# A change to a kernel

A Trainium2 kernel in raw Bass. Each change is traced through the code before it is run; then its result is given, and at the end why.

## The inputs

From the reference program:

~~~python
D_MODEL = 2048
BATCH = 1
SEQ = 256
DEPTH = 1
N_META = 16
SB_HEADS = 8
SB_HEAD_DIM = D_MODEL // 16
SB_WIDTH = SB_HEADS * SB_HEAD_DIM
POOL_WINDOWS = (2, 4, 8, 16)
POOL_GROUPS = len(POOL_WINDOWS)
POOL_WIDTH = D_MODEL // 2
POOL_GROUP_DIM = POOL_WIDTH // POOL_GROUPS
Q_BLOCK = 128
RMS_EPS = 1e-6
IN_SIZES = (SB_WIDTH, SB_WIDTH, SB_WIDTH, SB_WIDTH, POOL_WIDTH, POOL_WIDTH, D_MODEL, D_MODEL)
IN_COLS = sum(IN_SIZES)
CHUNK = 64
RET_HEADS = 8
RET_DK = D_MODEL // 16
RET_DV = D_MODEL // RET_HEADS
GDN_HEADS = 16
GDN_DK = D_MODEL // GDN_HEADS
GDN_DV = D_MODEL // GDN_HEADS
CONV_K = 4
XATTN_HEADS = 4
XATTN_DH = D_MODEL // XATTN_HEADS
MEM_TOKENS = 256
D_FF = 4 * D_MODEL
ROPE_THETA = 10000.0
NORM_EPS = 1e-6
GDN_QKV = 2 * GDN_HEADS * GDN_DK + GDN_HEADS * GDN_DV
IN_SPLITS = (RET_HEADS * RET_DK, RET_HEADS * RET_DK, RET_HEADS * RET_DV, RET_HEADS * RET_DV,
             GDN_QKV, GDN_HEADS, GDN_HEADS, GDN_HEADS * GDN_DV, D_MODEL, D_MODEL)
def setup_inputs(seed=0):
    out = dict(first_inputs(seed))
    for name, value in second_inputs(seed + 1).items():
        if name != "x":
            out[name + "_2"] = value
    return out
def setup_inputs(seed=0):
    import zlib
    import numpy as np
    out = dict(_drawn_inputs(seed))
    spreads = {}
    factors = {'norm_gain': 4.155,
     'norm_mix_g_2': 3.348,
     'ret_gn_g_2': 8.0,
     'gdn_norm_g_2': 8.0,
     'norm_x_g_2': 8.0,
     'norm_mem_g_2': 8.0,
     'norm_ffn_g_2': 13.912,
     'norm_final_g_2': 7.729}
    for name, (base, spread) in spreads.items():
        noise = np.random.default_rng([zlib.crc32(name.encode()), seed]).standard_normal(out[name].shape)
        drawn = base * np.exp(spread * noise) if base else spread * noise
        out[name] = jnp.asarray(drawn.astype(out[name].dtype))
    for name, factor in factors.items():
        out[name] = (out[name] * factor).astype(out[name].dtype)
    return out
~~~

## The kernel

This version passes the check below. Parts that the changes do not touch are left out, as marked.

~~~python
import numpy as np
import concourse.bass as bass
from concourse import mybir
ALU = mybir.AluOpType
ACT = mybir.ActivationFunctionType
F32 = mybir.dt.float32
F32R = mybir.dt.float32r
I32 = mybir.dt.int32
P = 128
D = 2048
NT = 16
T = 256
META = 16
L = T + META
UNIT = 2048
# ... lines 16 to 18 left out
    def add(tag, i, src, c0, nu=2, r0=0, kt=8, nc=256):
# ... lines 20 to 111 left out
def program(nc, A, dbg=None):
    PE, AC, DV, PO, SP = "tensor", "scalar", "vector", "gpsimd", "sync"
# ... lines 114 to 157 left out
    def place(off, shape, dt=F32, name=None):
        made[0] += 1
        return nc.alloc_sbuf_tensor_at(name or f"t{made[0]}", shape, dt, offset=off)
    def fixed(shape, dt=F32, name=None):
        n = 4
        for s in shape[1:]:
            n *= s
        off = at[0]
        at[0] = off + (n + 63) // 64 * 64
        assert at[0] <= end, (name, at[0] - end)
# ... lines 168 to 177 stand in the diff
    NTMP = 4
    tmps, tmps_r = [], []
    for i in range(NTMP):
        t, o = fixed([P, 512], F32, f"tmp{i}")
        tmps.append(t)
# ... lines 183 to 188 stand in the diff
            self.off = off
        def get(self, shape, dt=F32):
            n = 4
            for s in shape[1:]:
                n *= s
            o = self.off
# ... lines 195 to 204 stand in the diff
    held = set()
    def side():
        while True:
            turn["side"] += 1
            b = SIDE[turn["side"] % len(SIDE)]
            if b not in held:
                return b
    tfree = [None] * NTMP
    kept = set()
    def tmp(keep=False):
        while True:
            turn["tmp"] += 1
            i = turn["tmp"] % NTMP
            if i not in kept:
                break
        if keep:
            kept.add(i)
            assert len(kept) < NTMP
        return i, tmps[i]
    def give(i, t):
        kept.discard(i)
        tfree[i] = t
    def C(name):
        o, n = CON[name]
        return con[:, o:o + n]
# ... lines 230 to 232 left out
    def act(ts, out, in_, func, **kw):
        return op(AC, ts, lambda q: q.activation(out, in_, func, **kw))
    def tt(ts, out, a, b, o):
        return op(DV, ts, lambda q: q.tensor_tensor(out, a, b, o))
    def ts_(ts, out, a, s1, s2, o0, o1=None):
        if o1 is None:
            return op(DV, ts, lambda q: q.tensor_scalar(out, a, s1, None, o0))
        return op(DV, ts, lambda q: q.tensor_scalar(out, a, s1, s2, o0, o1))
    def stt(ts, out, a, s, b, o0, o1):
        return op(DV, ts, lambda q: q.scalar_tensor_tensor(out=out, in0=a, scalar=s, in1=b, op0=o0, op1=o1))
    def cp(ts, out, a):
        return op(DV, ts, lambda q: q.tensor_copy(out, a))
    def mm(ts, out, lhsT, rhs, start=True, stop=True, last=False):
        return op(PE, ts, lambda q: q.matmul(out, lhsT, rhs, start=start, stop=stop, skip_group_check=True), inc=last)
    def tr(ts, out, in_, ident=None, last=False):
# ... lines 248 to 256 left out
    for pi, (tag, idx, src, r0, c0, nu, kt, ncol) in enumerate(pairs()):
# ... lines 258 to 261 left out
    def load_to(n):
        while state["dma"] < min(n, len(units)):
            j = state["dma"]
            state["dma"] += 1
            _, _, kt, ncol = units[j]
            w = kt * ncol
            loaded[j] = dma(SP, [lo_done.get(j - RAW)], f"raw{j % RAW}", raw[j % RAW][:, 0:w], A["wall"][j, :, 0:w])
    def halves(j):
        _, _, kt, ncol = units[j]
        w = kt * ncol // 2
        return [slice(0, w), slice(w, 2 * w)]
    def hi_to(n):
        while state["hi"] < min(n, len(units)):
# ... lines 275 to 277 left out
            hi_done[j] = [act([loaded[j], used.get(j - SPL)], whi[j % SPL][:, c], raw[j % RAW][:, c], ACT.Copy) for c in halves(j)]
    def lo_to(n):
        while state["lo"] < min(n, 2 * len(units)):
            j, k = divmod(state["lo"], 2)
            state["lo"] += 1
            hi_to(j + 1)
            c = halves(j)[k]
            t = tt([hi_done[j][k], loaded[j]], wlo[j % SPL][:, c], raw[j % RAW][:, c], whi[j % SPL][:, c].bitcast(F32), ALU.subtract)
            lo_done.setdefault(j, []).append(t)
            if k == 1:
                load_to(j + 1 + RAW)
    def split_to(n):
        lo_to(2 * n)
    gens = []
    def slot():
        for g in list(gens):
            try:
                next(g)
            except StopIteration:
                gens.remove(g)
    def drain():
        while gens:
            slot()
    order = pairs()
    pos = [0]
    half = [False]
    def pair(kind, tag, H, evac):
# ... lines 305 to 312 stand in the diff
            split_to(j + SPL - 1)
            hi_to(j + SPL)
            s = j % SPL
            wh = whi[s][:, 0:kt * ncol].rearrange("p (t c) -> p t c", t=kt)
# ... lines 317 to 366 stand in the diff
        h = Bhi[:, i:i + 2, :].rearrange("p a b -> p (a b)")
        l = Blo[:, i:i + 2, :].rearrange("p a b -> p (a b)")
        t = split(ts, h, l, src)
        btok[i] = btok[i + 1] = t
        return t
    def to_A(i, src, ts):
        t = split(ts, Ahi[:, i * T:(i + 2) * T], Alo[:, i * T:(i + 2) * T], src)
        atok[i] = atok[i + 1] = t
# ... lines 375 to 378 left out
    def precise(ts, y, v, scale, eps, w):
        a = ts_([ts[0]], w, v, scale, eps, ALU.mult, ALU.add)
        b = tt([a, ts[1]], w, w, y, ALU.mult)
        b = stt([b], w, w, -0.5, y, ALU.mult, ALU.mult)
        return [a, stt([b], y, w, 1.5, y, ALU.add, ALU.mult)]
    class Norm:
        def __init__(self, acc, ts):
            self.acc, self.tok, self.ts = acc, None, ts
        def add(self, src, ts, gain=None):
            i, t = tmp()
            dst = t[:, :] if self.tok else self.acc[:, :]
            w = [ts, tfree[i]] if self.tok else [ts, self.ts]
# ... lines 391 to 394 left out
            if self.tok:
                a = tfree[i] = tt([a, self.tok], self.acc[:, :], self.acc[:, :], t[:, :], ALU.add)
            self.tok = a
        def fold(self):
            a = self.acc
            self.tok = tt([self.tok], a[:, 0:T], a[:, 0:T], a[:, T:2 * T], ALU.add)
# ... lines 401 to 420 left out
        atok[k] = stt([a], lo, src, gain, hi.bitcast(F32), ALU.mult, ALU.subtract)
# ... lines 422 to 424 left out
    qT = ar.get([P, 8, T])
    kT = ar.get([P, 8 * L + 112])
    v = ar.get([P, 3, 1024])
    Macc = ar.get([P, NT, T])
    Macc_end = ar.off
    spb = [ar.get([P, 416]) for _ in range(2)]
    ab = [ar.get([P, 416]) for _ in range(2)]
    r0 = ar.get([P, L])
    vst = place(Macc_end, [P, 2 * L + 112])
    ar2 = Arena(q0)
    hs = ar2.get([P, NT, L])
    ub = [ar2.get([P, L]) for _ in range(2)]
    pa = [ar2.get([P, 2, L]) for _ in range(2)]
# ... lines 438 to 440 left out
    ar3 = Arena(boff)
    acc0 = ar3.get([P, 2 * L])
    sq0 = [ar3.get([P, 2 * L]) for _ in range(2)]
    def load_hs(i):
        return dma(SP, [], f"hs{i}", hs[:, 4 * i:4 * i + 4, :], A["hsT"][:, 4 * i:4 * i + 4, :])
# ... lines 446 to 451 left out
    t_con = dma(SP, [], "con", con[:, :], A["con"])
    load_to(3)
    t_pw = dma(SP, [], "pw", poolw[:, :, :], A["poolw"])
    t_x = dma(SP, [], "x", X[:, :, :], A["xT"])
    for k in range(NT):
# ... lines 457 to 462 stand in the diff
        src = hs[:, 2 * j:2 * j + 2, :].rearrange("p a b -> p (a b)")
        if j == 0:
            last = act([t_hs[0]], acc0[:, :], src, ACT.Square)
        else:
            a = act([t_hs[j // 2], sqf[j % 2]], sq0[j % 2][:, :], src, ACT.Square)
            last = sqf[j % 2] = tt([a, last], acc0[:, :], acc0[:, :], sq0[j % 2][:, :], ALU.add)
    last = tt([last], acc0[:, 0:L], acc0[:, 0:L], acc0[:, L:2 * L], ALU.add)
    hs_done = now()
    def first_factor():
        b = side()
        t = mm([last, t_con], bank[b][:, 0:L], C("ones"), acc0[:, 0:L], last=True)
        v = bank[b][:, 0:L]
        a = rsqrt([t], r0[:, :], v, 1.0 / D, C("eps6"))
        bfree[b] = precise([[t, a], a], r0[:, :], v, 1.0 / D, 1e-6, acc0[:, L:2 * L])
# ... lines 477 to 484 stand in the diff
        t_r0.append(first_factor())
        t_first.extend(hs_done + now())
        yield
    t_first = []
# ... lines 489 to 491 left out
    def pool_group(g, u, ut):
# ... lines 493 to 497 left out
        while n < w:
# ... lines 499 to 501 left out
            for m in range(2):
                last = tt([st, utok["pa"][k % 2]], dst[:, m, lo:L], src(m)[:, lo:L], src(m)[:, lo - n:L - n], ALU.add)
# ... lines 504 to 508 left out
        for m in range(2):
            pooltok[2 * g + m] = stt([st, ut], pooled[:, 2 * g + m, :], src(m)[:, META:L], 1.0 / w, u(m)[:, META:L],
# ... lines 511 to 514 left out
    def ev_u(bs, t, j):
        c = [tt([t, ufree[0], t_first, t_r0], ub[m][:, :], bs[m][:, 0:L], r0[:, :], ALU.mult) for m in range(2)]
        ufree[0] = pool_group(j, lambda m: ub[m], c)
        return c
    for j in range(4):
        half[0] = j == 0
        pair("W", "u", HA("w"), ev_u)
    half[0] = False
    gptok = [None] * 8
# ... lines 524 to 530 stand in the diff
        gptok[2 * j] = gptok[2 * j + 1] = b
        return z
    for j in range(4):
        pair("T", "gp", HA("m"), ev_gp)
    def g_mix():
        for g in range(4):
            b = side()
            for m in range(2):
                for k in range(2):
                    t = mm([bfree[b], t_pw, pooltok[2 * g + k]], bank[b][:, m * T:(m + 1) * T],
                           poolw[:, 2 * g + k, m * 128:(m + 1) * 128], pooled[:, 2 * g + k, :],
                           start=m == 0 and k == 0, stop=k == 1, last=k == 1)
            i, x = tmp()
            for m in range(2):
                a = stt([t, gptok[2 * g + m], tfree[i]], x[:, m * T:(m + 1) * T], bank[b][:, m * T:(m + 1) * T],
                        V("pool_scale", 2 * g + m), gpool[:, 2 * g + m, :], ALU.mult, ALU.mult)
            bfree[b] = a
            tfree[i] = to_B(2 * g, x[:, :], [a, t_first])
            yield
        mixdone.extend(now())
    mixdone = []
# ... lines 552 to 558 stand in the diff
        for m in range(2):
            h = 2 * j + m
            ktok[h] = a = tt([t, t_first, t_pad, t_r0], kT[:, h * L:(h + 1) * L], bs[m][:, 0:L], r0[:, :], ALU.mult)
        return a
    vsfree = [None]
    def ev_v(bs, t, j):
        c = [tt([t, vsfree[0], t_pad2, t_r0], vst[:, m * L:(m + 1) * L], bs[m][:, 0:L], r0[:, :], ALU.mult) for m in range(2)]
        gens.append(g_v(j, c))
        return c
    def g_v(j, c):
        yield
        for m in range(2):
            b = side()
            for k in range(3):
                t = tr([c, bfree[b], t_con, t_pad2], bank[b][:, k * 128:(k + 1) * 128],
                       vst[:, m * L + k * 128:m * L + (k + 1) * 128], last=k == 2)
            h = 2 * j + m
            a = cp([t, mixdone], v[:, :, h * 128:(h + 1) * 128],
# ... lines 577 to 581 left out
    t_pad = op(PO, [t_first], lambda q: q.memset(kT[:, 8 * L:8 * L + 112], 0.0))
    for j in range(4):
        pair("T", "q", HA("m"), ev_q)
    for j in range(4):
        pair("W", "k", HA("w"), ev_k)
    drain()
    t_pad2 = op(PO, [mixdone], lambda q: q.memset(vst[:, 2 * L:2 * L + 112], 0.0))
    for j in range(4):
        pair("W", "v", HA("w"), ev_v)
# ... lines 591 to 595 left out
        for lo, n, b0 in ((0, 128, META), (256, 128, 0), (400, 16, 0)):
# ... lines 597 to 600 left out
    def g_att(h):
# ... lines 602 to 612 left out
        bfree[z] = t1
# ... lines 614 to 616 left out
        for k, (lo, hi, q) in enumerate(COLS):
            mm([bfree[e], t1], bank[e][:, lo:hi], kT[:, h * L + k * 128:h * L + (k + 1) * 128], qT[:, h, q:T],
               start=True, stop=False)
            for k2 in range(k, 3):
                lo2, hi2, q2 = COLS[k2]
                t = mm([], bank[e][:, lo + q2 - q:hi], C("ntri") if k2 == k else C("nones"), sp[:, lo2:hi2],
# ... lines 623 to 625 left out
        bfree[e] = t1
# ... lines 627 to 629 left out
        for k, (lo, hi, q) in enumerate(COLS):
            t = mm([bfree[o], t1, vtok[h], vtok[min(h + 1, 7)]], bank[o][:, q:T], v[:, k, h * 128:(h + 1) * 128],
                   a[:, lo:hi], start=k == 0, stop=k == 2, last=k == 2)
        afree[s] = t
        otok[h] = cp([t], qT[:, h, :], bank[o][:, 0:T])
        bfree[o] = otok[h]
        yield
    def g_heads():
        g = []
        h = 0
        while h < 8 or g:
# ... lines 641 to 643 left out
            for x in list(g):
                try:
                    next(x)
                except StopIteration:
# ... lines 648 to 661 stand in the diff
    def M2(j):
# ... lines 663 to 669 stand in the diff
        pair("T", "mp", HA("m"), ev_gate)
        pair("T", "pu", HB, ev_pu)
    drain()
    t_pu = now()
# ... lines 674 to 680 stand in the diff
               qT[:, 2 * j:2 * j + 2, :].rearrange("p a b -> p (a b)"), ALU.mult)
        tfree[i] = to_B(2 * j, x[:, :], [c, t_pu])
        return z
    for j in range(4):
# ... lines 685 to 691 stand in the diff
    for j in range(8):
        pair("T", "ma", HA("m"), ev_gate)
        if j == 7:
            h_read = [(PE, count[PE])]
            for k in range(7):
                to_A(2 * k, M2(k), [macc[k], h_read])
        pair("T", "au", HB, ev_au)
    to_A(14, M2(7), [macc[7], h_read])
    def X2(j):
        return X[:, 2 * j:2 * j + 2, :].rearrange("p a b -> p (a b)")
    xtok = [None] * 8
    late = []
    def ev_res(norm):
# ... lines 705 to 714 stand in the diff
            return xtok[j]
        return f
    xread = [t_x] * 8
    ar = Arena(boff)
    Macc2 = ar.get([P, NT, T])
# ... lines 720 to 727 left out
    ftok = ar.get([P, 2])
    fmem = ar.get([P, 2])
# ... lines 730 to 734 left out
    rqk = [[ar.get([P, 2, T]) for _ in range(2)] for _ in range(2)]
    rr = [ar.get([P, 2, T]) for _ in range(2)]
    rv = [ar.get([P, 2, 512]) for _ in range(2)]
    Gt = [ar.get([P, 4, T]) for _ in range(2)]
# ... lines 739 to 745 left out
    g12 = ar.get([P, NT])
    rs = place(st_at, [P, T])
    acc = [place(yn_at + 2048 * i, [P, 512]) for i in range(2)]
# ... lines 749 to 753 left out
    t_bar = now()
# ... lines 755 to 762 left out
    rb2 = rs2.unsqueeze(1).broadcast_to([P, 2, T])
# ... lines 764 to 766 left out
    def g_trig():
# ... lines 768 to 772 left out
        a = ts_([a, t_con], ang[:, :], ang[:, :], C("invf"), None, ALU.mult)
        b = ts_([a], nn[:, :], ang[:, :], 1.0 / (2 * PI), None, ALU.mult)
        b = ts_([b], nn[:, :], nn[:, :], MAGIC, None, ALU.add)
        b = ts_([b], nn[:, :], nn[:, :], MAGIC, None, ALU.subtract)
        yield
        for c in (C1, C2, C3):
            a = stt([a, b], ang[:, :], nn[:, :], -c, ang[:, :], ALU.mult, ALU.add)
        PI_IN = 3.1415925
        a = ts_([a], ang[:, :], ang[:, :], PI_IN, -PI_IN, ALU.min, ALU.max)
        t_sin = act([a, t_bar], sinb[:, :], ang[:, :], ACT.Sin)
        yield
        a = ts_([a, t_sin], ang[:, :], ang[:, :], PI / 2, None, ALU.add)
        b = ts_([a], nn[:, :], ang[:, :], PI, -2 * PI, ALU.is_gt, ALU.mult)
        a = tt([a, b], ang[:, :], ang[:, :], nn[:, :], ALU.add)
        a = ts_([a], ang[:, :], ang[:, :], PI_IN, -PI_IN, ALU.min, ALU.max)
# ... lines 788 to 798 left out
    both = Both()
    fac = {}
    def g_mem():
        fac["mem"] = nm.by_token(fmem[:, :], 1e-6, t_bar, gtm[:, 0, 0:2])
        yield
    def flush(norm):
        while late:
            k = late.pop(0)
# ... lines 807 to 813 stand in the diff
        if j == 4:
            nm.fold()
            gens.append(g_mem())
    drain()
    t_bar = now()
    a_read = [(PE, count[PE])]
    for k in range(NT):
        gained(k, T, X[:, k, :], g12[:, k:k + 1], [xtok[k // 2], t_g12, a_read])
        if k == 3:
            flush(both)
    def g_factors():
        for n in (n2, n1):
            n.fold()
        n2.tok = stt([n1.tok, n2.tok], acc[1][:, 0:T], acc[0][:, 0:T], 1e-6, acc[1][:, 0:T], ALU.mult, ALU.add)
        b = side()
        t2 = n2.sums(bank[b][:, 0:T], bfree[b])
        t2 = act([t2], rs2, bank[b][:, 0:T], ACT.Ln, scale=1.0 / D, bias=C("eps12"))
        t2 = act([t2], rs2, rs2, ACT.Exp, scale=-0.5)
        bfree[b] = precise([t2, t2], rs2, bank[b][:, 0:T], 1.0 / D, 1e-12, acc[1][:, T:2 * T])
        fac["mix"] = bfree[b][1]
        yield
        fac["tok"] = n2.by_token(ftok[:, :], 1e-12, [], gtm[:, 0, 0:2])
# ... lines 836 to 838 left out
        for k in range(NT):
            xtok[k // 2] = stt([atok[k], t_r], X[:, k, :], X[:, k, :], V("final_gain", k), rs[:, :], ALU.mult, ALU.mult)
            if k % 4 == 3:
                yield
        rprev["ST"] = xtok[7]
# ... lines 844 to 847 left out
    gt = {}
# ... lines 849 to 853 left out
    def g_gab(i, x, a):
        s = side()
        for k in range(2):
            t = tr([a, bfree[s], t_con], bank[s][:, 32 * k:32 * (k + 1)], x[0:32, k * 128:(k + 1) * 128], C("ident")[0:32, 0:32], last=k == 1)
        give(i, t)
# ... lines 859 to 861 left out
        a1 = tt([t, t_bar, t_vec], gtm[:, :, :], b[:, :, 0:16], dtb, ALU.add)
        a2 = act([t, t_bar, a1], beta[:, :, :], b[:, :, 16:32], ACT.Sigmoid)
# ... lines 864 to 866 left out
        a4 = act([t_vec, t_bar], ea[:, :], V("alog", 0, 16), ACT.Exp)
        a5 = stt([a3], gtm[:, :, :], gtm[:, :, :], 0.0, gtm2[:, :, :], ALU.max, ALU.add)
        gt["la"] = stt([a5, a4], la[:, :, :], gtm[:, :, :], -1.0, ea[:, :].unsqueeze(1).broadcast_to([P, 2, 16]),
                       ALU.mult, ALU.mult)
        gt["beta"] = a2
        bfree[s] = [a1, a2]
# ... lines 873 to 876 left out
        for k in range(2):
            mm([gt["la"], bfree[s], t_con], bank[s][:, k * 16:(k + 1) * 16], C("ltc"), la[:, k, :])
            t = mm([], bank[s][:, 32 + k * 16:32 + (k + 1) * 16], C("su"), la[:, k, :], last=k == 1)
        c = bank[s][:, 0:32].rearrange("p (t c) -> p t c", t=2)
        x1 = act([t], cum[:, :, :], c, ACT.Copy)
        x2 = act([t], e2[:, :, :], bank[s][:, 32:64].rearrange("p (t c) -> p t c", t=2), ACT.Exp)
        x3 = act([x1], bg[:, :, :], cum[:, :, :], ACT.Exp)
        x4 = tt([x3, gt["beta"]], bg[:, :, :], bg[:, :, :], beta[:, :, :], ALU.mult)
        bfree[s] = x2
        gt["cum"], gt["e2"], gt["bg"] = x1, x2, x4
        yield
    rtok = {}
# ... lines 889 to 895 stand in the diff
    def ev_rv(bs, t, i):
# ... lines 897 to 910 stand in the diff
        return z
# ... lines 912 to 918 stand in the diff
            gens.append(g_ret(h))
        return z
    def g_ret(h):
        c2 = cosb[:, :].unsqueeze(1).broadcast_to([P, 2, T])
        s2 = sinb[:, :].unsqueeze(1).broadcast_to([P, 2, T])
        rt = []
        for n in range(2):
            b = side()
            src = rqk[h % 2][n]
            t = mm([rtok[n, h], bfree[b], t_con], bank[b][:, :], C("rot"), src[:, :, :].rearrange("p a b -> p (a b)"), last=True)
            i, x = tmp()
            x3 = x[:, :].rearrange("p (a b) -> p a b", a=2)
            a1 = tt([t, trig["sin"], tfree[i]], x3, bank[b][:, :].rearrange("p (a b) -> p a b", a=2), s2, ALU.mult)
            bfree[b] = a1
            a2 = tt([rtok[n, h], trig["cos"], rprev["rr"], t_bar], rr[n][:, :, :], src[:, :, :], c2, ALU.mult)
            rfree[n, h] = [a2, t]
            a3 = tt([a1, a2], rr[n][:, :, :], rr[n][:, :, :], x3, ALU.add)
            tfree[i] = a3
# ... lines 937 to 939 left out
        for e in range(2):
            b = side()
            mm([rt, bfree[b]], bank[b][:, 0:256], rr[1][:, e, 0:128], rr[0][:, e, :])
            t = mm([], bank[b][:, 256:384], rr[1][:, e, 128:256], rr[0][:, e, 128:256], last=True)
# ... lines 944 to 948 left out
        w = [rtok["rv", h, 0], rtok["rv", h, 1]]
        V_ = rv[h % 2]
        bs = []
        for e in range(2):
            b = side()
            bs.append(b)
            cs = slice(e * 256, (e + 1) * 256)
# ... lines 956 to 1006 left out
    def block(where, shape=(P, 4, 128)):
        where.append(ar.off)
        return ar.get(list(shape))
    cst = block(kpos, (P, 2, T + 3))
    cacc = block(kpos, (P, 2, T))
    qkv = [block(kpos) for _ in range(3)]
    dM, dU, ecr = [block(kpos) for _ in range(3)]
    set0 = [block(vpos) for _ in range(6)]
    gz = [block(vpos, (P, 2, T))]
    kbg = block(vpos)
    set1_at = ar.off
    set1 = [ar.get([P, 4, 128]) for _ in range(6)]
# ... lines 1019 to 1023 left out
    gz.append(ar.get([P, 2, T]))
    elast = [ar.get([P, 4, 2]) for _ in range(2)]
    vn = place(Ahi_off + 4 * NT * T, [P, 2, 128])
    S = place(Alo_off + 4 * NT * T, [P, 2, 128])
    cacc_r = place(kpos[1], [P, 512], F32R)
    ones_r = place(con_off + 4 * CON["su"][0], [P, P], F32R)
    t_z = []
    gd = {}
    gfree = {}
# ... lines 1033 to 1035 left out
    def bc(name):
        return C(name).unsqueeze(1).broadcast_to([P, 4, 128])
    def ev_conv(n):
        def f(bs, t, h):
            nonlocal t_bar
            if not t_z:
                drain()
                dump("yr", Macc[:, :, :])
# ... lines 1044 to 1050 stand in the diff
    def g_conv(n, h, a):
        o = VEC["conv_w_2"][0] + (16 * n + 2 * h) * 4
        y = []
        for m in range(2):
            w = lambda k: vec[:, o + 4 * m + k:o + 4 * m + k + 1]
            b = ts_([a, gfree.get("cacc"), t_vec], cacc[:, m, :], cst[:, m, 0:T], w(0), None, ALU.mult)
            for k in range(1, 4):
                b = stt([b], cacc[:, m, :], cst[:, m, k:T + k], w(k), cacc[:, m, :], ALU.mult, ALU.add)
# ... lines 1059 to 1061 left out
        gfree["cst"] = b
        j, s = tmp(True)
        sgm = act([y, tfree[j]], s[:, :], f2(cacc), ACT.Sigmoid)
        yield
        if n == 2:
            z = tt([sgm, y, gfree.get(("qkv", 2))], f2(qkv[2]), f2(cacc), s[:, :], ALU.mult)
            gd["v", h] = z
            give(j, z)
            gfree["cacc"] = z
# ... lines 1071 to 1073 left out
        z = tt([sgm, y, gfree.get(("qkv", n))], x, f2(cacc), s[:, :], ALU.mult)
        sq = act([z], s[:, :], x, ACT.Square)
        hi = act([sq], cacc_r[:, :], s[:, :], ACT.Copy)
# ... lines 1077 to 1080 left out
        mm([hi, t_z, bfree[b]], bank[b][:, :], ones_r[:, :], cacc_r[:, :], start=True, stop=False)
        t = mm([lo], bank[b][:, :], ones_r[:, :], tmps_r[j][:, :], start=False, stop=True, last=True)
        gfree["cacc"] = t
        r = rsqrt([t], s[:, :], bank[b][:, :], 1.0, C("eps6"))
        bfree[b] = r
        yield
        y = stt([r, z], x, x, float(128 ** -0.5) if n == 0 else 1.0, s[:, :], ALU.mult, ALU.mult)
# ... lines 1088 to 1101 stand in the diff
    def g_gdn(h):
        s = h % 2
        hd = [2 * h, 2 * h, 2 * h + 1, 2 * h + 1]
        q_, k_, v_ = qkv
        col = lambda x: x[:, :, 2 * h:2 * h + 2].rearrange("p t h -> p h t").unsqueeze(3).broadcast_to([P, 2, 2, 128])
        four = lambda x: x.rearrange("p (a t) b -> p a t b", t=2)
        bk = lambda b: bank[b][:, :].rearrange("p (a b) -> p a b", a=4)
        old = gfree.get(("set", h - 2))
        b1 = side()
        for k in range(4):
            t1 = mm([gt["la"], bfree[b1], t_con], bank[b1][:, k * 128:(k + 1) * 128],
                    la[:, k % 2, hd[k]:hd[k] + 1].broadcast_to([P, 128]), C("ltc"), last=k == 3)
        b2 = side()
        for k in range(4):
            t2 = mm([gd["k", h], bfree[b2]], bank[b2][:, k * 128:(k + 1) * 128], k_[:, k, :], k_[:, k, :], last=k == 3)
        e = act([t1, gfree.get("ecr"), t_bar], f2(ecr), bank[b1][:, :], ACT.Exp)
        el = act([e, old, t_bar], elast[s][:, :, :], ecr[:, :, 63:128:64], ACT.Copy)
        a1 = tt([t1, e, gt["cum"], gfree.get("dM"), t_bar], four(dM[:, :, :]), col(cum), four(bk(b1)), ALU.subtract)
        bfree[b1] = [e, a1]
        a2 = ts_([a1, gfree.get("dU"), t_bar], f2(dU), f2(dM), 0.0, None, ALU.max)
        a3 = ts_([a2], f2(dM), f2(dM), 0.0, None, ALU.min)
# ... lines 1123 to 1127 left out
        for k in range(4):
            t3 = mm([gd["q", h], bfree[b3]], bank[b3][:, k * 128:(k + 1) * 128], k_[:, k, :], q_[:, k, :], last=k == 3)
        m = tt([a4, t2, old], Mn[s][:, :, :], bk(b2), dM[:, :, :], ALU.mult)
        gfree["dM"] = m
        held.discard(b2)
        bfree[b2] = m
        m = tt([m, t_con], Mn[s][:, :, :], Mn[s][:, :, :], bc("strict"), ALU.mult)
        m = tt([m, gt["beta"]], four(Mn[s][:, :, :]), four(Mn[s][:, :, :]), col(beta), ALU.mult)
        w = tt([t3, a5, old], qkt[s][:, :, :], bk(b3), dU[:, :, :], ALU.mult)
        gfree["dU"] = w
        bfree[b3] = w
# ... lines 1139 to 1146 left out
        bfree[b1] = c
# ... lines 1148 to 1150 left out
        bfree[b2] = y2
# ... lines 1152 to 1191 left out
        bfree[b1] = wt
# ... lines 1193 to 1195 left out
        for ch in range(4):
            t_, r0 = ch // 2, 64 * (ch % 2)
# ... lines 1198 to 1219 left out
            if ch < 3:
# ... lines 1221 to 1225 left out
                for g in range(2):
                    if ch == 0:
                        st2.append(cp([t3, st, t_bar], S[:, g, :], bank[b2][:, g * 128:(g + 1) * 128]))
                    else:
                        st2.append(stt([t3, st, el], S[:, g, :], S[:, g, :], elast[s][:, 2 * g + t_, ch % 2:ch % 2 + 1],
# ... lines 1231 to 1233 left out
            else:
                gfree["vn"] = t2
                gfree["S"] = t2
            oo = cp([t2, gfree.get("ob"), t_bar], ob[:, :, ch * 64:(ch + 1) * 64], bank[b1][:, 0:128].rearrange("p (a b) -> p a b", a=2))
# ... lines 1238 to 1240 left out
        gfree["set", h] = t2
        j, sx = tmp(True)
        sq = act([oo, tfree[j]], sx[:, :], f2(ob), ACT.Square)
        yield
        b1 = side()
        t = mm([sq, bfree[b1]], bank[b1][:, :], C("ones"), sx[:, :], last=True)
        r = rsqrt([t], sx[:, :], bank[b1][:, :], 1.0 / 128, C("eps6"))
        bfree[b1] = r
        yield
        z = stt([r], f2(ob), f2(ob), V("gdn_norm_g_2", 0), sx[:, :], ALU.mult, ALU.mult)
        give(j, z)
        z = tt([z, gd["g", h]], f2(ob), f2(ob), f2(gz[h % 2]), ALU.mult)
        gfree["gz", h] = z
        macc[h] = gfree["ob"] = tt([z, macc[h]], M2b(h), M2b(h), f2(ob), ALU.add)
        yield
    half[0] = True
    pair("G", "gab", HA("t"), ev_gab)
    def M2b(j):
        return Macc[:, 2 * j:2 * j + 2, :].rearrange("p a b -> p (a b)")
    for h in range(8):
# ... lines 1261 to 1274 stand in the diff
    kfree = [gfree["cst"], gfree["cacc"], gfree["qkv", 0], gfree["qkv", 1], gfree["qkv", 2], gfree["dM"], gfree["dU"], gfree["ecr"]]
    kpc = mblk
    vpc = [place(o, [P, 2, 256]) for o in vpos]
    t_mb = [dma(PO, [kfree[j]], f"mb{j}", mblk[j][:, :], A["memT"][:, 2 * j:2 * j + 2, :].rearrange("p a b -> p (a b)"))
            for j in range(8)]
    def apply(src, toks, r, t_r, gain, ts, hq):
        free = [None] * len(hq)
        pend = []
        def low():
            j, h, a = pend.pop(0)
            lo = Alo[:, 2 * j * T:2 * (j + 1) * T]
            atok[2 * j] = atok[2 * j + 1] = free[j % len(hq)] = tt([a], lo, h, Ahi[:, 2 * j * T:2 * (j + 1) * T].bitcast(F32), ALU.subtract)
        for j in range(8):
            h = hq[j % len(hq)]
            a = []
            for m in range(2):
                a.append(stt([t_r, toks[j], free[j % len(hq)], ts], h[:, m * T:(m + 1) * T], src(2 * j + m), gain(2 * j + m),
                             r, ALU.mult, ALU.mult))
            pend.append((j, h[:, :], act([a, ts], Ahi[:, 2 * j * T:2 * (j + 1) * T], h[:, :], ACT.Copy)))
            if j:
                low()
        low()
    apply(lambda k: mblk[k // 2][:, (k % 2) * T:(k % 2 + 1) * T], [[t_mb[j], t_rmem] for j in range(8)], bank[b_mem][:, 0:T], t_rmem,
          lambda k: V("norm_mem_g_2", k), h_read, mblk)
    mb_read = [atok[2 * j] for j in range(8)]
    held.discard(b_mem)
# ... lines 1301 to 1311 stand in the diff
    drain()
    half[0] = False
    dump("merged", Macc[:, :, :])
    for j in range(8):
        pair("N", "mv", HA("t"), ev_mv)
    h_read = [(PE, count[PE])]
    for j in range(8):
        to_A(2 * j, M2b(j), [macc[j], h_read])
    t_bar = now()
    ar = Arena(rest_at)
    hq = [ar.get([P, 512]) for _ in range(2)]
# ... lines 1323 to 1326 left out
    ar = Arena(set1_at)
    qx = [ar.get([P, 4, T]) for _ in range(2)]
    pxs = ar.get([P, 2, T])
    pT = ar.get([P, 2, T])
    assert ar.off <= rest_at
# ... lines 1332 to 1338 stand in the diff
        gained(k, T, X[:, k, :], V("norm_x_g_2", k), [xtok[k // 2], a_read])
        if k == 3:
            flush(norm)
    mem_read = t_bar
    def g_finish(norm, ts):
        norm.fold()
        fac["r"] = norm.finish(rs[:, :], ts)
        yield
    gens.append(g_finish(norm, t_bar))
    xread[:] = [[atok[2 * j], atok[2 * j + 1]] for j in range(8)]
    rb = rs[:, :].unsqueeze(1).broadcast_to([P, 2, T])
    qxt = {}
# ... lines 1351 to 1357 stand in the diff
    SC = float(512 ** -0.5)
    xo_t = [None] * 8
    def g_x(h):
        yield
        b = side()
        for n in range(2):
            for k in range(4):
                t = mm([qxt[2 * h], qxt[2 * h + 1], kxt[2 * h], kxt[2 * h + 1], bfree[b]], bank[b][:, n * T:(n + 1) * T],
                       qx[h % 2][:, k, n * 128:(n + 1) * 128], kpc[2 * h + k // 2][:, (k % 2) * T:(k % 2 + 1) * T], start=k == 0, stop=k == 3, last=k == 3)
        xf["q", h] = t
        s3 = bank[b][:, :].rearrange("p (n m) -> p n m", n=2)
        a = op(DV, [t, t_bar, xf.get("mx")], lambda q: q.reduce_max(mx[:, :], s3, mybir.AxisListType.X))
        a = ts_([a], mx[:, :], mx[:, :], -SC, None, ALU.mult)
        for n in range(2):
            p = act([a, xf.get("p"), xf.get("sm"), t_bar], pxs[:, n, :], s3[:, n, :], ACT.Exp, bias=mx[:, n:n + 1], scale=SC,
                    accum_out=sm[:, n:n + 1])
        bfree[b] = p
        xf["mx"] = p
        r = op(DV, [p], lambda q: q.reciprocal(sm[:, :], sm[:, :]))
        for n in range(2):
            p2 = ts_([r, p], pxs[:, n, :], pxs[:, n, :], sm[:, n:n + 1], None, ALU.mult)
        xf["sm"] = p2
# ... lines 1380 to 1387 left out
        xf["p"] = t
        c = cp([t, xf.get("pT"), t_bar], pT[:, :, :].rearrange("p a b -> p (a b)"), bank[b][:, :])
        bfree[b] = c
        yield
        for d in range(2):
            b = side()
            for e in range(2):
                k = 2 * d + e
                for mt in range(2):
                    t = mm([c, bfree[b], vxt[2 * h], vxt[2 * h + 1]], bank[b][:, e * T:(e + 1) * T],
                           vpc[2 * h + k // 2][:, mt, (k % 2) * 128:(k % 2 + 1) * 128], pT[:, mt, :], start=mt == 0, stop=mt == 1, last=mt == 1)
            xo_t[2 * h + d] = cp([t, mem_read], Mx[:, 4 * h + 2 * d:4 * h + 2 * d + 2, :].rearrange("p a b -> p (a b)"), bank[b][:, :])
            bfree[b] = xo_t[2 * h + d]
        xf["pT"] = t
# ... lines 1402 to 1409 left out
        pair("T", "xq", HA("t"), ev_xq)
        if j == 5:
            norm = Norm(acc, now())
    a_read = [(PE, count[PE])]
    atok[12:16] = [None] * 4
# ... lines 1415 to 1421 stand in the diff
    for k in range(NT):
        gained(k, T, X[:, k, :], V("norm_ffn_g_2", k), [xtok[k // 2], a_read])
        if k == 3:
            flush(norm)
    gens.append(g_finish(norm, now()))
    xread[:] = [[atok[2 * j], atok[2 * j + 1]] for j in range(8)]
# ... lines 1428 to 1434 stand in the diff
    norm = Norm(place(kpos[0], [P, 512]), now())
    for b in range(8):
        for j in range(4):
            pair("T", "f1", HA("t"), ev_f1)
        for j in range(8):
# ... lines 1440 to 1445 left out
    for j in range(8):
        for m in range(2):
            k = 2 * j + m
            t = stt([t_r, xtok[j]], Mx[:, k, :], X[:, k, :], V("norm_final_g_2", k), rs[:, :], ALU.mult, ALU.mult)
        if j % 2 == 1:
            outs.append(dma(SP, [t], "out", A["out"][:, 2 * j - 2:2 * j + 2, :], Mx[:, 2 * j - 2:2 * j + 2, :]))
    wait(SP, [outs[-1], dumps])
    assert state["next"] == len(units) and pos[0] == len(order)
    with nc.Block() as block:
        @block.tensor
        def _(q):
# ... lines 1457 to 1459 left out
        def _(q):
# ... lines 1461 to 1463 left out
        def _(q):
# ... lines 1465 to 1467 left out
        def _(q):
# ... lines 1469 to 1471 left out
        def _(q):
# ... lines 1473 to 1479 left out
def layout(inputs):
    g = {k: np.asarray(v) for k, v in inputs.items()}
    order = pairs()
    wall = np.zeros((sum(p[5] for p in order), P, UNIT), np.float32)
    n = 0
    for tag, idx, src, r0, c0, nu, kt, ncol in order:
# ... lines 1486 to 1507 left out
def kernel(**inputs):
# ... lines 1509 to 1512 left out
    A = {k: nc.dram_tensor(f"in_{k}", a.shape, mybir.dt.from_np(a.dtype), kind="ExternalInput").ap() for k, a in arrays.items()}
    A["out"] = nc.dram_tensor("out_0", (P, NT, T), F32, kind="ExternalOutput").ap()
# ... lines 1515 to 1518 left out
~~~

## The check

Each version is built for the chip and then run in the instruction-level simulator with its race detector on. The run must end, and the outputs must be finite and agree with the reference within bounds. A version can fail by a data race, a semaphore race, a deadlock, NaN or inf, wrong values, a read of memory that it has not written, or a refusal by the build. The simulator fills memory that was never written with NaN and refuses most reads of bytes that still belong to an earlier tile.

## Change 1, to the kernel above

~~~diff
--- before.py
+++ after.py
@@ -168,10 +168,15 @@
         return place(off, shape, dt, name), off
     RAW, SPL = 3, 3
     raw = [fixed([P, UNIT], F32, f"raw{i}")[0] for i in range(RAW)]
-    whi = [fixed([P, UNIT], F32R, f"whi{i}")[0] for i in range(SPL)]
-    wlo = [fixed([P, UNIT], F32R, f"wlo{i}")[0] for i in range(SPL)]
+    whi, wlo, wall = [], [], []
+    for i in range(SPL):
+        h, o = fixed([P, UNIT], F32R, f"whi{i}")
+        whi.append(h)
+        wlo.append(fixed([P, UNIT], F32R, f"wlo{i}")[0])
+        wall.append(place(o, [P, 2, UNIT], F32R))
     Ahi, Ahi_off = fixed([P, NT * L], F32R, "Ahi")
     Alo, Alo_off = fixed([P, NT * L], F32R, "Alo")
+    Aall = place(Ahi_off, [P, 2, NT * L], F32R)
     X, _ = fixed([P, NT, T], F32, "X")
     con, con_off = fixed([P, NCON], F32, "con")
     vec, _ = fixed([P, NVEC], F32, "vec")
@@ -183,6 +188,7 @@
         tmps_r.append(place(o, [P, 512], F32R))
     Bhi, boff = fixed([P, 8, T], F32R, "Bhi")
     Blo, _ = fixed([P, 8, T], F32R, "Blo")
+    Ball = place(boff, [P, 2, 8, T], F32R)
     arena0 = at[0]
     class Arena:
         def __init__(self, off):
@@ -195,10 +201,11 @@
             self.off = o + (n + 63) // 64 * 64
             assert self.off <= end, ("arena", shape, self.off - end)
             return place(o, shape, dt)
-    bank = [nc.alloc_psum_tensor(f"bank{i}", [P, 512], F32) for i in range(8)]
+    psum = nc.alloc_psum_tensor("psum", [P, 8 * 512], F32)
+    bank = [psum[:, 512 * i:512 * (i + 1)] for i in range(8)]
     bfree = [None] * 8
     turn = {"main": 0, "side": 0, "tmp": 0}
-    MAIN, SIDE = [0, 1, 2, 3], [4, 5, 6, 7]
+    MAIN, SIDE = [0, 2], [4, 5, 6, 7]
     def mainbank():
         turn["main"] += 1
         return MAIN[turn["main"] % len(MAIN)]
@@ -305,8 +312,8 @@
         t, idx, src, r0, c0, nu, kt, ncol = order[pos[0]]
         assert t == tag, (t, tag)
         pos[0] += 1
-        bs = [mainbank(), mainbank()] if kind == "W" else [mainbank()]
-        free = [bfree[b] for b in bs]
+        b0 = mainbank()
+        free = [bfree[b0], bfree[b0 + 1]]
         for k in range(nu):
             j = state["next"]
             state["next"] += 1
@@ -317,50 +324,61 @@
             wl = wlo[s][:, 0:kt * ncol].rearrange("p (t c) -> p t c", t=kt)
             for i in range(kt):
                 w0 = [free, hi_done[j][2 * i // kt], lo_done[j][2 * i // kt]]
+                hh, hl, both, tok = H(k * kt + i)
+                assert tok, (tag, k, i)
                 for m in range(1 if kind == "G" else 2):
-                    hh, hl, tok = H(k * kt + i)
-                    assert tok, (tag, k, i)
-                    first = k == 0 and i == 0 and (m == 0 or kind == "W")
+                    cs = slice(m * 128, (m + 1) * 128)
+                    out = bank[b0 + m]
+                    if kind == "G":
+                        out = out[0:ncol, 0:T]
+                        mul = [(out, wh[:, i, :], hh), (out, wh[:, i, :], hl), (out, wl[:, i, :], hh)]
+                    elif kind == "W":
+                        out = out[:, 0:L]
+                        mul = [(out, wh[:, i, cs], hh), (out, wh[:, i, cs], hl), (out, wl[:, i, cs], hh)]
+                    elif kind == "N":
+                        mul = [(two(out), hh[:, cs], wall[s][:, :, i * ncol:(i + 1) * ncol]), (out[:, 0:T], hl[:, cs], wh[:, i, :])]
+                    else:
+                        mul = [(two(out), wh[:, i, cs], both), (out[:, 0:T], wl[:, i, cs], hh)]
+                    first = k == 0 and i == 0
                     end_ = k == nu - 1 and i == kt - 1
-                    if kind == "G":
-                        out = bank[bs[0]][0:ncol, 0:T]
-                        mul = [(wh[:, i, :], hh), (wh[:, i, :], hl), (wl[:, i, :], hh)]
-                    elif kind == "N":
-                        out = bank[bs[0]][:, m * ncol:(m + 1) * ncol]
-                        mul = [(hh[:, m * 128:(m + 1) * 128], wh[:, i, :]), (hh[:, m * 128:(m + 1) * 128], wl[:, i, :]),
-                               (hl[:, m * 128:(m + 1) * 128], wh[:, i, :])]
-                    else:
-                        n = L if kind == "W" else T
-                        out = bank[bs[m]][:, 0:n] if kind == "W" else bank[bs[0]][:, m * T:(m + 1) * T]
-                        cs = slice(m * 128, (m + 1) * 128)
-                        mul = [(wh[:, i, cs], hh), (wh[:, i, cs], hl), (wl[:, i, cs], hh)]
-                    for x, (a, b) in enumerate(mul):
-                        last = (m == 1 or kind == "G") and i == kt - 1 and x == 2
-                        t_ = mm([w0, tok], out, a, b, start=first and x == 0, stop=end_ and x == 2, last=last)
+                    for x, (o, a, b) in enumerate(mul):
+                        stop = x == len(mul) - 1
+                        last = (m == 1 or kind == "G") and i == kt - 1 and stop
+                        t_ = mm([w0, tok], o, a, b, start=first and x == 0, stop=end_ and stop, last=last)
                 if 2 * (i + 1) == kt:
                     if half[0]:
                         slot()
                     lo_to(2 * (j + SPL) - 1)
             used[j] = t_
             if k == nu - 1:
-                fr = evac([bank[b] for b in bs], t_, idx)
-                for b in bs:
-                    bfree[b] = fr
+                if kind in "TN":
+                    v = psum[:, 512 * b0:512 * b0 + 1024].rearrange("p (m h c) -> p m h c", m=2, h=2)
+                    n, y = tmp(True)
+                    y = two(y[:, :])
+                    t_ = act([t_, tfree[n]], y, v[:, :, 1, :], ACT.Copy)
+                    t_ = bfree[b0] = bfree[b0 + 1] = tt([t_], y, v[:, :, 0, :], y, ALU.add)
+                    give(n, evac([y], t_, idx))
+                else:
+                    bfree[b0] = bfree[b0 + 1] = evac([bank[b0], bank[b0 + 1]], t_, idx)
             slot()
-            lo_to(2 * (j + SPL))
+            if not (lazy[0] and k == nu - 1):
+                lo_to(2 * (j + SPL))
+    lazy = [False]
+    def two(x):
+        return x if len(x.shape) == 3 else x.rearrange("p (a b) -> p a b", a=2)
     def HA(w):
         def f(k):
             if w == "w":
                 o = k * L
-                return Ahi[:, o:o + L], Alo[:, o:o + L], atok[k]
+                return Ahi[:, o:o + L], Alo[:, o:o + L], None, atok[k]
             if w == "m":
                 o = k * L + META
             else:
                 o = k * T
-            return Ahi[:, o:o + T], Alo[:, o:o + T], atok[k]
+            return Ahi[:, o:o + T], Alo[:, o:o + T], Aall[:, :, o:o + T], atok[k]
         return f
     def HB(k):
-        return Bhi[:, k, :], Blo[:, k, :], btok[k]
+        return Bhi[:, k, :], Blo[:, k, :], Ball[:, :, k, :], btok[k]
     atok = [None] * NT
     btok = [None] * 8
     def to_B(i, src, ts):
@@ -457,6 +475,7 @@
         gained(k, L, hs[:, k, :], V("norm_gain", k), t_hs[k // 4])
         if k == 3:
             split_to(1)
+    split_to(2)
     last = None
     sqf = [None] * 2
     for j in range(8):
@@ -477,8 +496,6 @@
         return bfree[b][1]
     rx = r0[:, META:L].unsqueeze(1).broadcast_to([P, 2, T])
     t_r0 = []
-    def two(x):
-        return x.rearrange("p (a b) -> p a b", a=2)
     def g_first():
         yield
         yield
@@ -524,7 +541,7 @@
     def ev_gp(bs, t, j):
         i, x = tmp()
         g = gpool[:, 2 * j:2 * j + 2, :].rearrange("p a b -> p (a b)")
-        z = tt([t, t_r0], two(g), two(bs[0][:, :]), rx, ALU.mult)
+        z = tt([t, t_r0], two(g), bs[0], rx, ALU.mult)
         a = act([z, tfree[i]], x[:, :], g, ACT.Sigmoid)
         b = tt([a], g, g, x[:, :], ALU.mult)
         tfree[i] = b
@@ -552,7 +569,7 @@
     gens.append(g_mix())
     qtok, ktok, vtok = [None] * 8, [None] * 8, [None] * 8
     def ev_q(bs, t, j):
-        a = stt([t, t_first, t_r0], qT[:, 2 * j:2 * j + 2, :], two(bs[0][:, :]), float(128 ** -0.5), rx, ALU.mult, ALU.mult)
+        a = stt([t, t_first, t_r0], qT[:, 2 * j:2 * j + 2, :], bs[0], float(128 ** -0.5), rx, ALU.mult, ALU.mult)
         qtok[2 * j] = qtok[2 * j + 1] = a
         return a
     def ev_k(bs, t, j):
@@ -648,14 +665,12 @@
                     g.remove(x)
             yield
     drain()
-    MAIN.remove(3)
-    SIDE.append(3)
     v_done = now()
     gens.append(g_heads())
     sg = {}
     def ev_gate(bs, t, j):
         i, x = tmp()
-        z = tt([t, tfree[i], t_r0], two(x[:, :]), two(bs[0][:, :]), rx, ALU.mult)
+        z = tt([t, tfree[i], t_r0], two(x[:, :]), bs[0], rx, ALU.mult)
         sg[0] = (i, act([z], x[:, :], x[:, :], ACT.Sigmoid))
         return z
     macc = [None] * 8
@@ -663,7 +678,7 @@
         return Macc[:, 2 * j:2 * j + 2, :].rearrange("p a b -> p (a b)")
     def ev_pu(bs, t, j):
         i, g = sg[0]
-        macc[j] = tt([t, g, mixdone], M2(j), bs[0][:, :], tmps[i][:, :], ALU.mult)
+        macc[j] = tt([t, g, mixdone], two(M2(j)), bs[0], two(tmps[i][:, :]), ALU.mult)
         tfree[i] = macc[j]
         return macc[j]
     for j in range(8):
@@ -674,7 +689,7 @@
     def ev_ga(bs, t, j):
         i, x = tmp()
         j2, y = tmp()
-        z = tt([t, tfree[j2], t_r0], two(y[:, :]), two(bs[0][:, :]), rx, ALU.mult)
+        z = tt([t, tfree[j2], t_r0], two(y[:, :]), bs[0], rx, ALU.mult)
         a = act([z, tfree[i]], x[:, :], y[:, :], ACT.Sigmoid)
         b = tfree[j2] = tt([a], x[:, :], y[:, :], x[:, :], ALU.mult)
         c = tt([b, otok[2 * j], otok[2 * j + 1]], x[:, :], x[:, :],
@@ -685,7 +700,7 @@
         pair("T", "ga", HA("m"), ev_ga)
     def ev_au(bs, t, j):
         i, g = sg[0]
-        a = tt([t, g], tmps[i][:, :], bs[0][:, :], tmps[i][:, :], ALU.mult)
+        a = tt([t, g], two(tmps[i][:, :]), bs[0], two(tmps[i][:, :]), ALU.mult)
         macc[j] = tt([a, macc[j]], M2(j), M2(j), tmps[i][:, :], ALU.add)
         tfree[i] = macc[j]
         return a
@@ -705,10 +720,10 @@
         def f(bs, t, j):
             if isinstance(j, tuple):
                 j = j[1]
-            xtok[j] = tt([t, xtok[j], xread[j]], X2(j), bs[0][:, :], X2(j), ALU.add)
+            xtok[j] = tt([t, xtok[j], xread[j]], two(X2(j)), bs[0], two(X2(j)), ALU.add)
             if norm is not None:
                 late.append(j)
-                if len(late) > 1:
+                if 1 < len(late) and j < 7:
                     k = late.pop(0)
                     norm.j = k
                     norm.add(X2(k), xtok[k])
@@ -807,7 +822,9 @@
             norm.j = k
             norm.add(X2(k), xtok[k])
     for j in range(8):
+        lazy[0] = j == 7
         pair("T", "wo", HA("t"), ev_res(both))
+        lazy[0] = False
         if j < 4:
             for m in range(2):
                 nm.add(Mm[:, 4 * j + 2 * m:4 * j + 2 * m + 2, :].rearrange("p a b -> p (a b)"), t_mem)
@@ -889,7 +906,7 @@
     rfree = {}
     def ev_rqk(n):
         def f(bs, t, h):
-            rtok[n, h] = stt([t, t_bar, fac["mix"], rfree.get((n, h - 2))], rqk[h % 2][n][:, :, :], two(bs[0][:, :]),
+            rtok[n, h] = stt([t, t_bar, fac["mix"], rfree.get((n, h - 2))], rqk[h % 2][n][:, :, :], bs[0],
                              1.0 if n == 0 else float(128 ** -0.5), rb2, ALU.mult, ALU.mult)
             return rtok[n, h]
         return f
@@ -897,14 +914,14 @@
         h, s = i // 2, i % 2
         for k in range(2):
             a = ts_([t, t_bar, fac["tok"], rfree.get(("rv", h - 2))], rv[h % 2][:, k, s * 256:(s + 1) * 256],
-                    bs[0][:, k * 256:(k + 1) * 256], ftok[:, k:k + 1], None, ALU.mult)
+                    bs[0][:, k, :], ftok[:, k:k + 1], None, ALU.mult)
         rtok["rv", h, s] = a
         return a
     def G2(h, s):
         return Gt[h % 2][:, 2 * s:2 * s + 2, :].rearrange("p a b -> p (a b)")
     def ev_rg(bs, t, i):
         h, s = i // 2, i % 2
-        z = tt([t, t_bar, fac["mix"], rfree.get(("gt", h - 2))], two(G2(h, s)), two(bs[0][:, :]), rb2, ALU.mult)
+        z = tt([t, t_bar, fac["mix"], rfree.get(("gt", h - 2))], two(G2(h, s)), bs[0], rb2, ALU.mult)
         j, x = tmp()
         a = act([z, tfree[j]], x[:, :], G2(h, s), ACT.Sigmoid)
         rtok["rg", h, s] = tfree[j] = tt([a], G2(h, s), G2(h, s), x[:, :], ALU.mult)
@@ -912,7 +929,7 @@
     def ev_gta(bs, t, i):
         h, s = i // 2, i % 2
         j, x = tmp()
-        z = tt([t, tfree[j], fac["mix"]], two(x[:, :]), two(bs[0][:, :]), rb2, ALU.mult)
+        z = tt([t, tfree[j], fac["mix"]], two(x[:, :]), bs[0], rb2, ALU.mult)
         a = act([z], x[:, :], x[:, :], ACT.Sigmoid)
         rtok["g", h, s] = tfree[j] = tt([a, rtok["rg", h, s]], G2(h, s), G2(h, s), x[:, :], ALU.mult)
         if s == 1:
@@ -1044,7 +1061,7 @@
                 t_bar = now()
                 t_z.append(op(PO, [t_bar], lambda q: q.memset(cst[:, :, 0:3], 0.0)))
                 t_z.append(act([t_bar, t_con], ones_r[:, :], C("ones"), ACT.Copy))
-            a = tt([t, gfree.get("cst"), t_z, t_bar], cst[:, :, 3:T + 3], two(bs[0][:, :]), rb2, ALU.mult)
+            a = tt([t, gfree.get("cst"), t_z, t_bar], cst[:, :, 3:T + 3], bs[0], rb2, ALU.mult)
             gens.append(g_conv(n, h, a))
             return a
         return f
@@ -1088,14 +1105,14 @@
         give(j, y)
         gd["qk"[n], h] = y
     def ev_gz(bs, t, h):
-        z = tt([t, gfree.get(("gz", h - 2)), t_bar], gz[h % 2][:, :, :], two(bs[0][:, :]), rb2, ALU.mult)
+        z = tt([t, gfree.get(("gz", h - 2)), t_bar], gz[h % 2][:, :, :], bs[0], rb2, ALU.mult)
         j, x = tmp()
         a = act([z, tfree[j]], x[:, :], f2(gz[h % 2]), ACT.Sigmoid)
         gd["gz", h] = tfree[j] = tt([a], f2(gz[h % 2]), f2(gz[h % 2]), x[:, :], ALU.mult)
         return z
     def ev_gtb(bs, t, h):
         j, x = tmp()
-        z = tt([t, tfree[j]], two(x[:, :]), two(bs[0][:, :]), rb2, ALU.mult)
+        z = tt([t, tfree[j]], two(x[:, :]), bs[0], rb2, ALU.mult)
         a = act([z], x[:, :], x[:, :], ACT.Sigmoid)
         gd["g", h] = tfree[j] = tt([a, gd["gz", h]], f2(gz[h % 2]), f2(gz[h % 2]), x[:, :], ALU.mult)
         return z
@@ -1261,14 +1278,17 @@
         pair("T", "dq", HA("t"), ev_conv(0))
         pair("T", "dk", HA("t"), ev_conv(1))
         pair("T", "dv", HA("t"), ev_conv(2))
+        if h == 7:
+            i_diag, diag = tmp(True)
+            for k in range(2):
+                t_diag = ts_([fac["mem"], t_con, tfree[i_diag]], diag[:, k * 128:(k + 1) * 128], C("ident"), fmem[:, k:k + 1],
+                             None, ALU.mult)
         pair("T", "gz", HA("t"), ev_gz)
         if h == 7:
-            i, x = tmp()
-            for k in range(2):
-                t = ts_([fac["mem"], t_con, tfree[i]], x[:, k * 128:(k + 1) * 128], C("ident"), fmem[:, k:k + 1], None, ALU.mult)
             b_mem = side()
             held.add(b_mem)
-            t_rmem = tfree[i] = mm([t, bfree[b_mem]], bank[b_mem][:, 0:T], C("ones"), x[:, 0:T], last=True)
+            t_rmem = mm([t_diag, bfree[b_mem]], bank[b_mem][:, 0:T], C("ones"), diag[:, 0:T], last=True)
+            give(i_diag, t_rmem)
         pair("T", "gtb", HA("t"), ev_gtb)
     h_read = [(PE, count[PE])]
     mblk = [place(o, [P, 512]) for o in kpos]
@@ -1301,11 +1321,11 @@
     bfree[b_mem] = mb_read
     kxt, vxt = [None] * 8, [None] * 8
     def ev_mk(bs, t, j):
-        kxt[j] = act([t, mb_read[j]], kpc[j][:, :], bs[0][:, :], ACT.Copy)
+        kxt[j] = act([t, mb_read[j]], two(kpc[j][:, :]), bs[0], ACT.Copy)
         return kxt[j]
     def ev_mv(bs, t, j):
         free = gfree["set", 6] if j < 6 else gfree["gz", 6] if j == 6 else gfree["kbg"]
-        vxt[j] = act([t, free], vpc[j][:, :, :], bs[0][:, :].rearrange("p (t c) -> p t c", t=2), ACT.Copy)
+        vxt[j] = act([t, free], vpc[j][:, :, :], bs[0], ACT.Copy)
         return vxt[j]
     for j in range(8):
         pair("T", "mk", HA("t"), ev_mk)
@@ -1332,7 +1352,9 @@
     Mx = place(boff, [P, NT, T])
     norm = Norm(acc, t_bar)
     for j in range(8):
+        lazy[0] = j == 7
         pair("T", "wo2", HA("t"), ev_res(norm))
+    lazy[0] = False
     dump("x2", X[:, :, :])
     a_read = [(PE, count[PE])]
     for k in range(NT):
@@ -1351,7 +1373,7 @@
     xf = {}
     def ev_xq(bs, t, j):
         h, s = j // 2, j % 2
-        qxt[j] = tt([t, fac["r"], t_bar, xf.get(("q", h - 2))], qx[h % 2][:, 2 * s:2 * s + 2, :], two(bs[0][:, :]), rb, ALU.mult)
+        qxt[j] = tt([t, fac["r"], t_bar, xf.get(("q", h - 2))], qx[h % 2][:, 2 * s:2 * s + 2, :], bs[0], rb, ALU.mult)
         if s == 1:
             gens.append(g_x(h))
         return qxt[j]
@@ -1415,7 +1437,9 @@
     for j in range(6):
         to_A(2 * j, Mx2(j), [xo_t[j], a_read])
     for j in range(8):
+        lazy[0] = j == 7
         pair("T", "xo", HA("t"), ev_res(norm))
+    lazy[0] = False
     half[0] = False
     dump("x3", X[:, :, :])
     a_read = [(PE, count[PE])]
@@ -1428,7 +1452,7 @@
     b_read = [None]
     def ev_f1(bs, t, i):
         j, x = tmp()
-        a = stt([t, tfree[j], fac["r"]], two(x[:, :]), two(bs[0][:, :]), 0.0, rb, ALU.max, ALU.mult)
+        a = stt([t, tfree[j], fac["r"]], two(x[:, :]), bs[0], 0.0, rb, ALU.max, ALU.mult)
         b = act([a], x[:, :], x[:, :], ACT.Square)
         tfree[j] = to_B(2 * i[1], x[:, :], [b, b_read[0] or fac["r"]])
         return a
~~~

### Trace

1. The hunks in order.
- Allocation: `wall[i]` [P,2,UNIT] over `whi`/`wlo`, `Aall` over `Ahi`/`Alo`, `Ball` over `Bhi`/`Blo`.
- PSUM is one tensor sliced into 8 banks; `MAIN` = [0, 2].
- `pair`: banks b0 and b0+1; T and N use two matmuls, the first 512 wide; the evacuation folds the halves into a kept tmp `y`; `lazy`; `two` moves up; `HA`/`HB` return `both`.
- `split_to(2)` added after the first `gained` loop.
- All T/N evacuations take `bs[0]` as the SBUF view `y` [P,2,T].
- `MAIN.remove(3)`, `SIDE.append(3)` go; SIDE stays at 4 banks.
- `ev_res`: `late.pop` is skipped at j = 7; `lazy` set for the last wo, wo2, xo pair.
- h == 7: `diag` is held across the `gz` pair.

2. Do the aliases line up? `whi` is 4·2048 = 8192 bytes, a multiple of 64, so `wlo` follows directly and `wall[s][:,1,:]` is `wlo[s]`. `Ahi` is 16·272·4 = 17408 bytes = 272·64, and `Alo` follows. `Bhi` is 8·256·4 = 8192 bytes. No new space is taken. Writers use the names `whi`, `wlo`, `Ahi`, `Alo`, `Bhi`, `Blo`; the readers wait on `hi_done`, `lo_done`, `atok`, `btok`. `to_A`, `to_B`, `gained` and `low()` set those tokens from the low-part write, which itself waits on the high-part write where printed (`split` is left out). Under the names `wall`, `Aall`, `Ball` nothing is ever written; in raw Bass these are placed addresses, and the bytes are written first through the other names.

3. Accumulation. For T, m goes to bank b0+m. At k=0, i=0, x=0 the matmul has `start=True` and writes all 512 columns: wh·hh in 0:256, wh·hl in 256:512. x=1 adds wl·hh to 0:256, where the bits were just set. One `start` per bank, 512 fp32 columns, one bank. For N: hh·wh, hh·wl, then hl·wh into 0:T; `ncol` = 256 is the default of `add`. `v` is "p (m h c)", with m stepping 512 columns inside the one tensor's row, so `v[:,:,0,:] + v[:,:,1,:]` is the full three-term sum per m. The `tt` has one PSUM input and one SBUF input, which is legal.

4. Bank tokens. `free = [bfree[b0], bfree[b0+1]]` is read at pair start. For T/N both are set to the `tt`, which waits on the `act` copy, so ScalarE and VectorE do not overlap on the banks. For W and G both take the evacuation's token. Main banks 0 to 3 and side banks 4 to 7 are disjoint. Four side banks against the former five: `held` blocks, among others, `b2` of `g_gdn` and `b_mem`; the users printed after `first_factor` wait on `bfree`. A side bank taken across a `yield` without `held` would be exposed; the lines of `g_att` and `g_gdn` that decide this are left out.

5. Release of `y`. `give(n, evac(...))` sets `tfree[n]` to the returned token, which must cover the last read of `bs[0]`. `ev_gp`, `ev_gate`, `ev_ga`, `ev_rg`, `ev_gta`, `ev_gz`, `ev_gtb` return `z`; `ev_au`, `ev_f1`, `ev_conv`, `ev_q` return `a`; each is the reader. `ev_rv` returns the second of two VectorE reads; the Trainium skill ("PSUM — Partial Sum Buffer") gives that queue as strict FIFO, and the token counts up on one engine. Covered.

6. Can `assert len(kept) < NTMP` fire? `g_conv` is appended inside the evacuation and first stepped by the following `slot()`; its second step keeps one slot with `tmp(True)`. With `half[0]` true there are two `slot()` calls per unit, and nu = 2, so three steps come before the next evacuation; n == 2 gives back after one yield, n = 0, 1 after a few more, the count partly left out. At the `gz` evacuation for h = 7, kept holds `diag`, `y`, and possibly `sx` of `g_gdn`: three, which passes. A fourth would need a lingering `g_conv`; `g_conv(2)` has ended by then. At `diag` itself: `diag`, perhaps `g_conv(1,7)`, perhaps `sx`. A fourth is conceivable but not shown.

7. Does the new `tmp(True)` collide with an unkept live tmp? The live one is the gate: `ev_gate` takes `i, x = tmp()` unkept, writes the sigmoid, stores `sg[0]`, and leaves `tfree[i]` unchanged until `ev_pu`/`ev_au`. Rotation without generators: gate pair `y` = slot n, gate = n+1, next pair's `y` = n+2. No overlap. In the mp/pu loop `g_heads` runs between; `g_att` uses `spb`/`ab` in the printed lines. In the ma/au loop `to_A` calls `split` directly. If two `tmp()` calls fell between, the gate would be at n+1, and `y` at n+4 = n; three would hit it. None are printed.

8. `ev_ga`: `y` = n kept, `x` = n+1, inner `y` = n+2; distinct. The next pair takes n+3, n, n+1 and waits on `tfree`. `ev_gp`, `ev_rg`, `ev_gz` set `tfree` at once. `diag` is written after `tfree[i_diag]`, kept across `gz`, and given back with `t_rmem`.

9. `split_to(2)` and `lazy`. `lo_to` writes `wlo[j % SPL]` after `hi_done[j][k]`, which waits on `used.get(j - SPL)`. `split_to(2)` covers units 0 and 1, both fresh slots and loaded by `load_to(3)`. With `lazy`, `lo_to(2*(j+3))` is skipped; the next unit j+1 opens with `split_to(j+1+SPL-1)` = `lo_to(2*(j+3))`, the same bound, so no half is lost. `used[j]` is set to the matmul token before `t_` is rebound. `lazy` is bound after the `def` but before the first call.

10. `late` at j = 7 now holds [6, 7]; `flush` runs `while late` at k == 3 for wo, wo2 and xo, before `g_factors` and `g_finish` fold. For the last f2 block, the flush falls in lines 1440 to 1445, left out; `flush` is a loop that drains any count. In wo, `xtok[k]` are all set before `gained` reads them.

11. Removed waits. Formerly a main-bank evacuation gated later matmuls; now the gate is the earlier `tt`. Do barriers such as `h_read` or `now()` lean on that? They count engine tokens at trace time and the evacuation is issued inside `pair` as before, so `now()` still includes it; `h_read` counts TensorE alone. `t_rmem` keeps its `bfree[b_mem]` wait.

12. Weighing. No fault follows from the printed lines. The open risks, in order of meeting: the `kept` assertion at h = 7, the 3-D float32r moving operand and 3-D PSUM output at build, reads under alias names, and the smaller side rotation during `g_heads` and `g_gdn`. The riskiest new access is the `act` write into `y`, closed by `act([t_, tfree[n]], ...)` with `give(n, evac(...))`. The forecast is a pass.

Verdict before the run: it passes the check (chance of passing: 66 in 100).

### Result

The version read memory that it had not written, or went out of bounds.

~~~text
RuntimeError: Attempt to read data for sbuf tensor t15_63 (id: 20) accessed memory that's potentially conflicting with
  - Ahi_61 (line 160, 
~~~

## Trying a fix

The message is cut after "line 160". Counting `place` calls, raw0 to raw2 are 1 to 3, each `whi`/`wlo`/`wall` triple takes three up to 12, `Ahi` is 13, `Alo` 14, and `Aall` is t15. So the first matmul of kind "T" (pair "gp") read `both` through `Aall`, while `gained` had written those bytes as `Ahi` and `Alo`. The added line `Aall = place(Ahi_off, ...)` set it off: the bytes still belong to `Ahi`, whatever the tokens say. `Ball` repeats the slip for `HB`, and `wall` for kind "N". Writer and reader must share one tensor. Rewriting the matmuls would lose the 512-wide form, so each pair becomes one allocation, with the high and low names as slices of it. `Alo_off` is recomputed because `S` needs it.

~~~diff
--- before.py
+++ after.py
@@ -169,13 +169,10 @@
     RAW, SPL = 3, 3
     raw = [fixed([P, UNIT], F32, f"raw{i}")[0] for i in range(RAW)]
-    whi, wlo, wall = [], [], []
-    for i in range(SPL):
-        h, o = fixed([P, UNIT], F32R, f"whi{i}")
-        whi.append(h)
-        wlo.append(fixed([P, UNIT], F32R, f"wlo{i}")[0])
-        wall.append(place(o, [P, 2, UNIT], F32R))
-    Ahi, Ahi_off = fixed([P, NT * L], F32R, "Ahi")
-    Alo, Alo_off = fixed([P, NT * L], F32R, "Alo")
-    Aall = place(Ahi_off, [P, 2, NT * L], F32R)
+    wall = [fixed([P, 2, UNIT], F32R, f"wall{i}")[0] for i in range(SPL)]
+    whi = [w[:, 0, :] for w in wall]
+    wlo = [w[:, 1, :] for w in wall]
+    Aall, Ahi_off = fixed([P, 2, NT * L], F32R, "Aall")
+    Alo_off = Ahi_off + 4 * NT * L
+    Ahi, Alo = Aall[:, 0, :], Aall[:, 1, :]
     X, _ = fixed([P, NT, T], F32, "X")
     con, con_off = fixed([P, NCON], F32, "con")
@@ -187,7 +184,6 @@
         tmps.append(t)
         tmps_r.append(place(o, [P, 512], F32R))
-    Bhi, boff = fixed([P, 8, T], F32R, "Bhi")
-    Blo, _ = fixed([P, 8, T], F32R, "Blo")
-    Ball = place(boff, [P, 2, 8, T], F32R)
+    Ball, boff = fixed([P, 2, 8, T], F32R, "Ball")
+    Bhi, Blo = Ball[:, 0, :, :], Ball[:, 1, :, :]
     arena0 = at[0]
     class Arena:
~~~

Every write and every read of the operand pairs now goes through one tensor, so ownership agrees. Sizes are multiples of 64 bytes, and all offsets and the total stay the same. New risks: a left-out line that needs a tensor rather than a slice, and a two-part read of `Aall` that spans the bytes of `vn`, if ownership is judged over the whole span. Faults behind the first one, in tmp reuse or in the sums, also remain possible. A pass is somewhat more likely than not. Chance of passing: 70 in 100.

The patched version passed the check.

The run confirms that the ownership refusal is gone and that no later fault was behind it; the patched version was not run on a chip. Addresses, sizes and waits are as before, so the patch quiets the check on a program that does the same, and gives nothing up. The `wall` and `Ball` hunks were not tested alone. That `gained` writes under the names `Ahi` and `Alo` rests partly on left-out lines. The count to `t15` assumes that `made` starts at zero and that no left-out line calls `place` before `raw0`; the suffixes in `Ahi_61` and `t15_63`, with `Alo` between them, agree with it.

## Why change 1 failed

The rule comes from the check and the message: the simulator refuses most reads under one tensor of bytes that another tensor still owns, and it refused this matmul's read. Before the change each matmul read its high or low operand under the name that had written it, so the question never arose.

Only the checker objects. `Alo` follows `Ahi` directly, the repair keeps every address and wait, and the read is ordered by `atok[k]`.

The trace in hindsight. Step 2 found the deciding fact and dismissed it: "Under the names `wall`, `Aall`, `Ball` nothing is ever written; in raw Bass these are placed addresses, and the bytes are written first through the other names." It assumed that the simulator tracks addresses alone. The check states that it refuses most reads of bytes that still belong to an earlier tile.

The passing kernel's printed overlays show what protects them: `cacc_r` and `ones_r` are written by `act` under their own names before a matmul reads them. `Aall`, `wall` and `Ball` have no such write.

Step 12 said "No fault follows from the printed lines" and listed "reads under alias names" third, although that read occurs on every schedule. It also called the `act` write into `y` the riskiest new access, but that write stands unchanged in the patched version. The byte counts of step 2 hold. Step 6 counts three steps before the next evacuation; with two `slot()` calls per unit and nu = 2 there are four, counting the one that first steps `g_conv`, which does not bear on this fault. The other listed risks, the 3-D operands, the `kept` assertion and the four side banks, stand unchanged in the patched version, which passed the check.

To carry over. When a change places a new tensor over existing SBUF tensors to read them as one operand, find a write under the new tensor's own name before its first read. Matching addresses and semaphore waits do not satisfy the simulator's ownership check; slices of a single allocation do.
